# A change to a kernel

A Trainium2 kernel in raw Bass. Each change is traced through the code before it is run; then its result is given, and at the end why.

## The inputs

From the reference program:

~~~python
D_MODEL = 1024
BATCH = 1
SEQ = 256
DEPTH = 2
N_MIXERS = 2
N_CONV_LAYERS = (DEPTH + 1) // 2
N_MLA_LAYERS = DEPTH // 2
N_DENSE_LAYERS = (DEPTH + 1) // 2
N_MOE_LAYERS = DEPTH // 2
CONV_WIDTH = 3
N_HEADS = 8
QK_NOPE_DIM = 128
QK_ROPE_DIM = 64
QK_HEAD_DIM = QK_NOPE_DIM + QK_ROPE_DIM
V_HEAD_DIM = 128
Q_LORA_RANK = 384
KV_LORA_RANK = 256
ROPE_THETA = 10000.0
Q_BLOCK = 128
D_FF_DENSE = 2816
N_EXPERTS = 8
TOP_K = 2
D_FF_EXPERT = 2048
EPS = 1e-6
N_A_LAYERS = (DEPTH + N_MIXERS - 1) // N_MIXERS
N_B_LAYERS = DEPTH // N_MIXERS
ATTN_HEAD_DIM = 128
ATTN_HEADS = D_MODEL // ATTN_HEAD_DIM
MOBA_BLOCK = 256
MOBA_TOPK = 3
Q_CHUNK = 128
SSM_EXPAND = 2
SSM_D_INNER = SSM_EXPAND * D_MODEL
SSM_HEAD_DIM = 64
SSM_HEADS = SSM_D_INNER // SSM_HEAD_DIM
SSM_GROUPS = 8
SSM_HEADS_PER_GROUP = SSM_HEADS // SSM_GROUPS
SSM_STATE = 128
SSM_CONV = 4
SSM_CHUNK = 128
SSM_CONV_DIM = SSM_D_INNER + 2 * SSM_GROUPS * SSM_STATE
D_FF = 2816
_drawn_inputs = setup_inputs
def setup_inputs(seed=0):
    out = dict(first_inputs(seed))
    for name, value in second_inputs(seed + 1).items():
        if name != "x":
            out[name + "_2"] = value
    return out
def setup_inputs(seed=0):
    import zlib
    import numpy as np
    out = dict(_drawn_inputs(seed))
    spreads = {}
    factors = {'mla_q_a_norm': 8.0,
     'mla_kv_a_norm': 5.093,
     'mla_q_norm': 8.0,
     'mla_k_norm': 6.369,
     'attn_q_norm_2': 5.921,
     'attn_k_norm_2': 6.226,
     'ssm_conv_b_2': 3.164,
     'ffn2_norm_2': 5.463,
     'ssm_d_2': 2.784,
     'ssm_norm_2': 10.627}
    for name, (base, spread) in spreads.items():
        noise = np.random.default_rng([zlib.crc32(name.encode()), seed]).standard_normal(out[name].shape)
        drawn = base * np.exp(spread * noise) if base else spread * noise
        out[name] = __import__('jax').numpy.asarray(drawn.astype(out[name].dtype))
    for name, factor in factors.items():
        out[name] = (out[name] * factor).astype(out[name].dtype)
    return out
~~~

## The kernel

This version passes the check below. Parts that the changes do not touch are left out, as marked.

~~~python
import itertools
import numpy as np
import concourse.bass as bass
from concourse import mybir
from concourse.alu_op_type import AluOpType as ALU
from contextlib import ExitStack
F32 = mybir.dt.float32
F32R = mybir.dt.float32r
I32 = mybir.dt.int32
ACT = mybir.ActivationFunctionType
AX = mybir.AxisListType
P = 128
# ... lines 13 to 16 left out
RAW = 6
SPLIT = 3
SLAB = 2048
# ... lines 20 to 22 left out
EXPERTS = 8
# ... lines 24 to 43 left out
def program(nc, a, out):
    ctx = ExitStack()
    with ctx:
        def sb(name, shape, dt=F32):
            return ctx.enter_context(nc.sbuf_tensor(name, shape, dt))
        def sem(name):
            return ctx.enter_context(nc.semaphore(name))
        raw = sb("raw", [P, RAW, SLAB])
        whi = sb("whi", [P, SPLIT, SLAB], F32R)
        wlo = sb("wlo", [P, SPLIT, SLAB], F32R)
        raw_full = [sem(f"raw_full{n}") for n in range(RAW)]
# ... lines 55 to 60 stand in the diff
        actB_hi = sb("actB_hi", [P, KT, SEQ], F32R)
        actB_lo = sb("actB_lo", [P, KT, SEQ], F32R)
        hT_hi = sb("hT_hi", [P, 2 * SEQ], F32R)
        hT_lo = sb("hT_lo", [P, 2 * SEQ], F32R)
        h_tok = sb("h_tok", [P, NT, FC])
# ... lines 66 to 75 left out
        n_half = sb("n_half", [P, 64])
# ... lines 77 to 86 left out
        gates = sb("gates", [P, NT, EXPERTS])
# ... lines 88 to 126 left out
        class Stage:
            def __init__(self, kind, kw):
# ... lines 129 to 132 left out
                self.scale, self.experts, self.gates = kw.get("scale"), kw.get("experts"), kw.get("gates")
# ... lines 134 to 140 left out
                self.norm_next = self.ffn_next = self.opened = None
        stages = []
        count = dict(slab=0, tp=0, hi=0, x=0, chunk=0, norm=0)
        def stage(kind, slabs=0, tp=0, hi=0, x=0, chunk=0, norm=0, **kw):
            f = Stage(kind, kw)
            for k, n in zip(("slab", "tp", "hi", "x", "chunk", "norm"), (slabs, tp, hi, x, chunk, norm)):
                count[k] += n
            stages.append(f)
        def ffn_stage(C, scale, experts=1, gates=None):
            stage("ffn", slabs=3 * C * experts, tp=C * experts, hi=C * experts, x=2 * experts, chunk=C * experts,
                  C=C, scale=scale, experts=experts, gates=gates,
                  fn=sum(f.kind == "ffn" and f.gates is None for f in stages))
        def norm_stage(gain, deferred=True):
            stage("norm", tp=4, hi=4, norm=1, gain=gain, deferred=deferred,
                  dm=sum(f.kind == "norm" and not f.deferred for f in stages))
        def norm_bank(f, b):
            return gu[:, b - 2] if f.m == 0 and b >= 2 else tp[:, (f.u0 + b) % 2]
        def out_stage(act):
            stage("out", slabs=4, x=2, act=act)
        conv_lo = sem("conv_lo")
        A, B = (actA_hi, actA_lo), (actB_hi, actB_lo)
        def conv_mixer():
            norm_stage((V_MIX, 0), deferred=False)
            stage("conv_in", slabs=12)
            out_stage(B)
        def latent_mixer():
            norm_stage((V_MIX, 8))
            stage("mla", slabs=14, tp=3, hi=3, x=2)
        def block_attention_mixer():
            norm_stage((V_MIX2, 0))
            stage("moba", slabs=16, x=2)
        def experts_mixture():
            norm_stage((V_FFN, 8))
            stage("router")
            ffn_stage(F_EXPERT // FC, None, EXPERTS, gates)
        def state_space_mixer():
            norm_stage((V_MIX2, 8))
            stage("ssm", slabs=33, tp=20, hi=12, x=2)
        def swiglu(gain, scale):
            norm_stage(gain)
            ffn_stage(D_FF // FC, scale)
# ... lines 182 to 205 left out
        (ml_tables, ml_down, ml_keys, ml_evac, ml_squared, ml_summed, ml_rstd, ml_ready, ml_transposed, ml_staged, ml_turned,
         ml_rstaged, ml_scores, ml_bias, ml_exp, ml_prob, ml_probT, ml_probcopy, ml_values, ml_ohi, ml_olo, ml_half,
         ml_gain) = [sem("ml_" + n) for n in (
             "tables", "down", "keys", "evac", "squared", "summed", "rstd", "ready", "transposed", "staged", "turned",
# ... lines 210 to 245 left out
        stages_used = stages
        for before, f, after in zip([None] + stages[:-1], stages, stages[1:] + [None]):
# ... lines 248 to 252 left out
        for f, after in zip(stages, stages[3:]):
            f.after_next = after.kind
        for f, after, next_after in zip(stages, stages[1:], stages[2:]):
            if f.gates is not None:
                f.norm_next, f.ffn_next = after, next_after
                after.opened = next_after.opened = True
# ... lines 259 to 261 left out
        slab_width = [w for f in stages for w in WIDTHS.get(f.kind, [SLAB] * (3 * f.C * f.experts if f.kind == "ffn" else 0))]
# ... lines 263 to 354 left out
        def mb_before(table, at):
            return sum(g < at for g in table)
# ... lines 357 to 372 left out
        def used(e, base, k, i=0, per=0):
            e.wait_ge(slab_used, base + k + 1 + SPLIT + RAW * i + RAW * per)
# ... lines 375 to 394 left out
            for k in range(2 + 6 * trips, 3 * C):
                fn(k, 0, 0)
        def ffn_kind(f, k, ex):
            if k < 2:
                return ("up_a", "up_b")[k], 0
# ... lines 400 to 405 stand in the diff
        hT_spare = [v[:, 2 * P:4 * P] for v in (hT_hi, hT_lo)]
        def each_expert(e, fn):
            def body(ex, first, last, pair):
                for k in range(2, 3 * (F_EXPERT // FC) + (0 if last else 2)):
                    fn(k, ex, first, last, pair)
# ... lines 411 to 425 left out
        def _(sp):
            def load(s, slot, width):
                sp.wait_ge(slab_split, s + 1)
                sp.dma_start(raw[:, slot, 0:width], slab_of(s, width)).then_inc(raw_full[slot], 16)
            def slab_of(s, width):
                return a["slabs"][s if isinstance(s, int) else bass.ds(s, 1)].rearrange(
                    "p n -> p n" if isinstance(s, int) else "o p n -> (o p) n")[:, 0:width]
            def ffn_loads(f):
                def at(k, i, ex):
                    load(f.s0 + k + 6 * i + 3 * f.C * ex, (f.s0 + k) % RAW, SLAB)
# ... lines 436 to 438 left out
            for f in stages_used:
                if f.kind == "ffn":
                    ffn_loads(f)
                else:
                    for n, width in enumerate(WIDTHS.get(f.kind, [])):
                        load(f.s0 + n, (f.s0 + n) % RAW, width)
# ... lines 445 to 450 left out
        def _(pool):
            def root(f):
                pool.wait_ge(norm_sum, 2 * (f.m + 1))
                pool.tensor_scalar(n_ms[:, f.m, :], n_sum[:, f.m, :], 1.0 / D, EPS, ALU.mult, ALU.add)
                pool.drain()
                pool.tensor_tensor(n_rstd[:, f.m, :], n_ms[:, f.m, :], n_half[:, 0:NT], ALU.pow).then_inc(norm_rstd, 1)
# ... lines 457 to 470 left out
            pool.memset(n_half[:, :], -0.5)
            pool.drain()
            if not stages_used[0].deferred:
                root(stages_used[0])
# ... lines 475 to 498 left out
            for f in stages_used:
                if f.kind == "router":
# ... lines 501 to 503 left out
                    pool.memset(r_tri, 1.0)
                    pool.iota(iota_i, pattern=[[1, P]], base=0, channel_multiplier=0)
                    pool.drain()
                    pool.tensor_copy(iota, iota_i)
# ... lines 508 to 513 stand in the diff
                    for t in range(NT):
                        for n in range(2):
                            pool.indirect_dma_start(y_back[t][n], None, y_rows[:, :],
                                                    bass.IndirectOffsetOnAxis(ap=back_row[:, 2 * t + n:2 * t + n + 1], axis=0),
                                                    bounds_check=(EXPERTS - 1) * P - 1, oob_is_err=False).then_inc(y_gathered, 16)
                if f.kind == "ssm":
# ... lines 520 to 528 left out
                    for g in range(GROUPS):
                        pool.wait_ge(sd_sq, 2 * (g + 1))
                        ss, rstd = [v.rearrange("p (t g) -> p t g", t=NT)[:, :, g] for v in (qk_ss[:, 0, :], qk_rstd[:, 0, :])]
                        pool.tensor_scalar(ss, ss, 1.0 / (D_INNER // GROUPS), EPS, ALU.mult, ALU.add)
                        pool.drain()
                        pool.tensor_tensor(rstd, ss, n_half[:, 0:NT], ALU.pow).then_inc(sd_root, 1)
# ... lines 535 to 565 left out
                if f.kind == "moba":
                    for n in range(4):
                        w, at = n % 2, slice(8 * (n // 2), 8 * (n // 2) + 8)
                        pool.wait_ge(mb_summed, n + 1)
                        if w == 0:
                            pool.tensor_scalar(qk_ss[:, 0, at], qk_ss[:, 0, at], HEAD * EPS, None, ALU.add)
                        else:
                            pool.tensor_scalar(qk_ss[:, 1, at], qk_ss[:, 1, at], 1.0 / HEAD, EPS, ALU.mult, ALU.add)
                        pool.drain()
                        pool.tensor_tensor(qk_rstd[:, w, at], qk_ss[:, w, at], n_half[:, 0:8], ALU.pow).then_inc(mb_rstd, 1)
                elif f.kind == "mla":
                    pool.wait_ge(lat_sum, 4)
                    pool.tensor_scalar(lat_ss[:, 1, :], lat_ss[:, 1, :], 1.0 / KV_RANK, EPS, ALU.mult, ALU.add)
                    pool.tensor_scalar(rope_key_mean[:, :], rope_key_ss[:, :], 1.0 / (QK_NOPE + QK_ROPE), EPS, ALU.mult, ALU.add)
                    pool.drain()
                    pool.tensor_tensor(lat_rstd[:, 1, :], lat_ss[:, 1, :], n_half[:, 0:NT], ALU.pow).then_inc(lat_root, 1)
                    pool.wait_ge(lat_sum, 6)
                    pool.tensor_scalar(lat_ss[:, 0, :], lat_ss[:, 0, :], 1.0 / Q_RANK, EPS, ALU.mult, ALU.add)
                    pool.drain()
                    pool.tensor_tensor(lat_rstd[:, 0, :], lat_ss[:, 0, :], n_half[:, 0:NT], ALU.pow).then_inc(lat_root, 1)
                    for n in range(6):
# ... lines 587 to 589 left out
                        if w == 0:
                            pool.tensor_scalar(qk_ss[:, 0, at], qk_ss[:, 0, at], (QK_NOPE + QK_ROPE) * EPS, None, ALU.add)
                            pool.drain()
                        pool.tensor_tensor(qk_rstd[:, w, at], qk_ss[:, w, at], n_half[:, 0:8 if w else 4], ALU.pow
                                           ).then_inc(ml_rstd, 1)
        @block.scalar
        def _(act):
            def split_hi(base, k, i, per):
                n0 = base + k
                act.wait_ge(raw_full[n0 % RAW], 16 * (n0 // RAW + 1) + 16 * i + 16 * per)
                act.wait_ge(slab_used, n0 + 1 + RAW * i + RAW * per)
                w = slab_width[n0]
                act.activation(whi[:, n0 % SPLIT, 0:w], raw[:, n0 % RAW, 0:w], ACT.Copy).then_inc(slab_hi, 1)
# ... lines 603 to 608 stand in the diff
                else:
                    act.wait_ge(x_ready, f.x0)
                for t in range(NT if f.deferred else 1):
                    act.activation(hn[:, t], x[:, t], ACT.Square, accum_out=n_sum[:, f.m, t:t + 1]).then_inc(norm_sum, 1)
            def norm_hi(f, bs):
                v, g0 = f.gain
                for b in bs:
                    act.wait_ge(tp_full, f.u0 + b + 1)
                    for j in range(2):
                        r = act.activation(actA_hi[:, 2 * b + j, :], norm_bank(f, b)[:, j * SEQ:(j + 1) * SEQ],
                                           ACT.Copy, scale=col(v, g0 + 2 * b + j))
                    r.then_inc(tp_hi, 1)
            def norm_early(f):
                if f is not None:
                    norm_hi(f, (0, 1))
            def norm_late(f):
                if f is not None:
                    norm_hi(f, (2, 3))
            def norm_squares(f):
                if f is not None:
# ... lines 629 to 639 left out
                        squares(f)
            def ffn(f, opening=False, rest=False):
                C = f.C
                def t_hi(c, i, ex, to=hT):
                    act.wait_ge(tp_full, f.u0 + c + 1 + 2 * i + C * ex)
# ... lines 645 to 650 stand in the diff
                        norm_squares(f.before)
                    if k == 1:
                        act.wait_ge(norm_rstd, f.m)
                    if kind == "up_b":
                        act.wait_ge(gu_half, f.c0 + c + 1 + 2 * i + C * ex)
                        act.activation(silu_g[:, 0, :], gu[:, 0, 0:FC], ACT.Silu,
                                       scale=n_rstd[:, f.m - 1, 0:1]).then_inc(gu_silu, 1)
                        used(act, f.s0, k, i, C // 2 * ex)
                        act.activation(silu_g[:, 1, :], gu[:, 1, 0:FC], ACT.Silu,
                                       scale=n_rstd[:, f.m - 1, 1:2]).then_inc(gu_silu, 1)
# ... lines 661 to 664 left out
                    elif kind == "down" and k == 3 * C - 1:
                        norm_early(f.after)
                positions(act, f, at, opening, rest)
            def opening(f, one_tile):
                norm(f.norm_next)
                ffn(f.ffn_next, opening=True)
            def first_silu(f):
                act.wait_ge(gu_half, f.c0 + 1)
                act.activation(silu_g[:, 0, :], gu[:, 0, 0:FC], ACT.Silu, scale=n_rstd[:, f.m - 1, 0:1]).then_inc(gu_silu, 1)
                used(act, f.s0, 1)
                act.activation(silu_g[:, 1, :], gu[:, 1, 0:FC], ACT.Silu, scale=n_rstd[:, f.m - 1, 1:2]).then_inc(gu_silu, 1)
            def routed(f):
                C = f.C
                v, g0 = V_FFN, KT
                def operand(q, kt, odd, base=2):
# ... lines 680 to 682 left out
                    r = act.activation(o[:, kt * P:(kt + 1) * P], acc[in_pair(kt, odd, base)], ACT.Copy, scale=col(v, g0 + kt))
                    if kt % 2 and odd:
                        r.then_inc(xg_hi_done, 1)
                def odd_operand():
                    act.drain()
                    act.activation(xg_hi[1], xg_odd, ACT.Copy).then_inc(odd_hi_done, 1)
                def result(e, odd):
                    act.wait_ge(y_stored, 16 * e)
                    act.activation(y_out[odd], acc[:, 0:2, :].rearrange("p b n -> p (b n)"), ACT.Copy).then_inc(yg_hi_done, 1)
# ... lines 692 to 694 left out
                def last_result(n):
# ... lines 696 to 699 left out
                    act.activation(yg_hi[:, 512 * n:512 * n + 512], acc[:, n], ACT.Copy).then_inc(yg_hi_done, 1)
                def at(k, ex, first, last, pair):
                    kind, c = ffn_kind(f, k, ex)
# ... lines 703 to 712 left out
                    t = 0 if first and k == 2 else c + 1 if kind == "down" and k != 3 * C - 1 else None
                    if t is not None:
                        act.wait_ge(tp_full, f.u0 + t + 1 + C * ex)
                        bank = tp[:, (f.u0 + t) % 2]
                        if t == 1 and last:
                            act.activation(put, bank[:, 2 * P:4 * P], ACT.Copy)
                        to = hT_spare if last and t == C - 1 else hT
                        act.activation(to[0][:, 0:2 * P], bank[:, 0:2 * P], ACT.Copy).then_inc(tp_hi, 1)
# ... lines 721 to 733 left out
            def mla(f):
                def positions_of(n):
                    return range(ML_AT[n], ML_AT[n] + (6 if n in (5, 6, 8, 9) else 8))
                def down_copied(c):
                    used(act, f.s0, 2 * c + 1)
                    bank, cs = ((gu, slice(Q_RANK, DOWN)), (acc, slice(0, Q_RANK)))[c]
                    for t in range(NT):
                        r = act.activation(mla_dn[:, t, cs], bank[:, t, 0:cs.stop - cs.start], ACT.Copy,
                                           scale=n_rstd[:, f.m - 1, t:t + 1])
                    r.then_inc(ml_down, 1)
                def latent_hi(b):
                    act.wait_ge(tp_full, f.u0 + b + 1)
                    for j in range(2 if b < 2 else 1):
                        kt = 6 + j if b == 0 else 2 * (b - 1) + j
                        v = col(V_KVA, j) if b == 0 else col(V_QA, kt)
                        r = act.activation((actB_hi if b == 0 else actA_hi)[:, kt, :],
                                           tp[:, (f.u0 + b) % 2, j * SEQ:(j + 1) * SEQ], ACT.Copy, scale=v)
# ... lines 751 to 760 left out
                def keys_copied(quad):
                    act.wait_ge(ml_keys, quad + 1)
                    act.wait_ge(lat_root, 1)
                    for t in range(NT):
                        r = act.activation(ml_k[quad][:, t].rearrange("p h n -> p (h n)"), ml_bank(4 * quad, t), ACT.Copy,
                                           scale=lat_rstd[:, 1, t:t + 1])
# ... lines 767 to 771 left out
                def values_copied(quad):
                    used(act, f.s0, 4 + 3 * quad)
                    for t in range(NT):
                        r = act.activation(ml_v[:, t, 512 * quad:512 * (quad + 1)], ml_bank(4 * quad + 1, t), ACT.Copy,
                                           scale=lat_rstd[:, 1, t:t + 1])
                    r.then_inc(ml_evac, 1)
                def queries_copied(pair):
# ... lines 779 to 782 left out
                    for t in range(NT):
                        r = act.activation(v[:, t], ml_bank(4 * quad + 2 + odd, t)[:, 0:384], ACT.Copy,
                                           scale=lat_rstd[:, 0, t:t + 1])
# ... lines 786 to 803 left out
                def staged(h):
# ... lines 805 to 808 left out
                    act.activation(ml_qkT[h % 2][:, SEQ:], ml_T[:, SEQ:], ACT.Copy).then_inc(ml_staged, 1)
                def exponents(h):
# ... lines 811 to 813 left out
                    for t in range(NT):
                        cs = slice(t * P, (2 * t + 1) * P)
                        r = act.activation(ml_p[h % 2][:, cs], ml_S[h % 2][:, cs], ACT.Exp, bias=s_neg[:, h, t:t + 1],
                                           scale=ml_stat(qk_rstd, 0, h, t), accum_out=s_sum[:, h, t:t + 1])
                    r.then_inc(ml_exp, 1)
                def probs_copied(h):
# ... lines 820 to 822 left out
                    act.activation(ml_pT[h % 3], ml_Pb[:, 0:384], ACT.Copy).then_inc(ml_probcopy, 1)
                def values_hi(h):
                    act.wait_ge(ml_values, h + 1)
                    act.activation(actB_hi[:, h, :], ml_T[:, 0:SEQ], ACT.Copy).then_inc(ml_ohi, 1)
# ... lines 827 to 882 left out
            def moba(f):
# ... lines 884 to 896 left out
                def staged(h):
# ... lines 898 to 900 left out
                    act.activation(mb_qkT[h % 2], mb_T, ACT.Copy).then_inc(mb_staged, 1)
                def exponents(h):
# ... lines 903 to 905 left out
                    for t in range(NT):
                        cs = slice(t * P, (2 * t + 1) * P)
                        r = act.activation(mb_p[:, cs], mb_S[h % 2][:, cs], ACT.Exp, bias=s_neg[:, h, t:t + 1],
                                           scale=mb_stat(qk_rstd, 0, h, t), accum_out=s_sum[:, h, t:t + 1])
                    r.then_inc(mb_exp, 1)
                def probs_copied(h):
# ... lines 912 to 914 left out
                    act.activation(mb_pT[h % 5], mb_P[:, 0:384], ACT.Copy).then_inc(mb_probcopy, 1)
                def values_hi(h):
                    act.wait_ge(mb_values, h + 1)
                    act.activation(actB_hi[:, h, :], mb_T[:, 0:SEQ], ACT.Copy).then_inc(mb_ohi, 1)
# ... lines 919 to 940 left out
            def ssm(f):
# ... lines 942 to 965 left out
                def step_exp(n):
# ... lines 967 to 979 left out
                    act.activation(m_buf[t], m_buf[t], ACT.Exp, scale=-1.0).then_inc(sd_exp, 1)
                    if n < 14:
                        rows_from(n + 2)
                def step_state(n):
                    act.wait_ge(sd_y, n + 1)
                    act.activation(state, gu[:, 0, 256:512], ACT.Copy).then_inc(sd_st, 1)
# ... lines 986 to 991 left out
                def group_hi(b):
# ... lines 993 to 995 left out
                    for j in range(2):
                        r = act.activation(hi_t[:, (2 * b + j) % KT, :], tp[:, 1, j * SEQ:(j + 1) * SEQ],
                                           ACT.Copy, scale=col(V_SNORM, 2 * b + j))
# ... lines 999 to 1012 left out
                act.activation(dt_heads, dt_psum, ACT.Copy).then_inc(dt_copied, 1)
                for p in range(16):
# ... lines 1015 to 1018 left out
                    for b in range(2):
                        r = act.activation(cv_x[p % 2][:, b * SEQ:(b + 1) * SEQ], banks6[p % 3][:, b * SEQ:(b + 1) * SEQ],
                                           ACT.Copy, scale=col(V_SCONV, 32 * (TAPS - 1) + 2 * p + b))
# ... lines 1022 to 1024 left out
                    if p == 1:
                        act.wait_ge(dt_ready, 1)
                        act.activation(dt_exp, dt_abs, ACT.Exp, scale=-1.0).then_inc(dt_e, 1)
                    if p == 8:
                        act.wait_ge(cum_full, 1)
                        act.activation(dt_heads, cum_T, ACT.Copy).then_inc(cum_copied, 1)
# ... lines 1031 to 1060 left out
            def tables():
                act.wait_ge(masks_ready, 2)
                act.activation(ident_r[:, :], ident[:, :], ACT.Copy)
                act.activation(later_r[:, :], aux2[:, 0:P], ACT.Copy)
                act.wait_ge(router_loaded, 16)
                act.activation(router_hi[:, :], router_w[:, :], ACT.Copy).then_inc(router_split, 1)
# ... lines 1067 to 1072 left out
            if not stages_used[0].deferred:
                squares(stages_used[0])
            ahead(0, -2)
            norm(stages_used[0])
            ahead(0, -1)
            for f in stages_used[1:]:
                if f is tables_at:
                    tables()
                if f.kind == "norm":
                    if not f.opened:
                        norm(f)
                elif f.kind == "router":
# ... lines 1085 to 1088 left out
                    act.activation(logits_T, acc[0:EXPERTS, 0, 0:SEQ], ACT.Copy).then_inc(router_copied, 1)
                    act.wait_ge(norm_rstd, f.m)
                    act.activation(rows_hi[:, 0, :], x[:, 0, :], ACT.Copy, scale=n_rstd[:, f.m - 1, 0:1]).then_inc(rows_hi_done, 1)
                    act.wait_ge(router_shift, 1)
                    act.activation(rt[1], rt[0], ACT.Exp).then_inc(router_exp, 1)
                    act.activation(rows_hi[:, 1, :], x[:, 1, :], ACT.Copy, scale=n_rstd[:, f.m - 1, 1:2]).then_inc(rows_hi_done, 1)
# ... lines 1095 to 1102 left out
                elif f.kind == "conv_in":
                    for n in range(12):
                        ahead(f.s0, n)
                        g = n // 3
                        if n % 3 == 0:
                            used(act, f.s0, n)
                            act.activation(cT, banks6[n % 3], ACT.Copy).then_inc(conv_c, 1)
                        if n % 3 == 2:
                            act.wait_ge(conv_g, g + 1)
                            act.activation(actB_hi[:, 2 * g:2 * g + 2, :].rearrange("p b n -> p (b n)"), gT,
                                           ACT.Copy).then_inc(conv_hi, 1)
# ... lines 1114 to 1117 left out
                elif f.kind == "ffn" and f.gates is not None:
                    one_tile_or_all(act, lambda: (routed(f), opening(f, True)),
                                    lambda: (act.sem_inc(y_stored, 16 * EXPERTS), ffn(f, rest=True), opening(f, False)))
                elif f.kind == "ffn":
                    ffn(f, rest=f.opened)
        @block.vector
        def _(dve):
            dve.memset(zero_r[:, :].bitcast(F32), 0.0).then_inc(zero_ready, 1)
            def split_lo(base, k, i, per):
                n0 = base + k
                dve.wait_ge(slab_hi, n0 + 1 + RAW * i + RAW * per)
                w = slab_width[n0]
                dve.tensor_tensor(wlo[:, n0 % SPLIT, 0:w], raw[:, n0 % RAW, 0:w], whi[:, n0 % SPLIT, 0:w].bitcast(F32),
                                  ALU.subtract).then_inc(slab_split, 1)
# ... lines 1132 to 1137 stand in the diff
                    dve.wait_ge(slab_hi, n0 + 1 + RAW * per)
                r = dve.tensor_tensor(wlo[:, n0 % SPLIT, hs], raw[:, n0 % RAW, hs], whi[:, n0 % SPLIT, hs].bitcast(F32),
                                      ALU.subtract)
                if half:
                    r.then_inc(slab_split, 1)
# ... lines 1143 to 1151 left out
            def norm_early(f):
                if f is not None:
                    norm_lo(f, (0, 1))
            def norm_late(f):
                if f is not None:
# ... lines 1157 to 1175 left out
            def add_half(n, source, scale=1.0):
                for t in range(NT):
                    xs = x[:, t, n * 512:(n + 1) * 512]
                    r = dve.scalar_tensor_tensor(xs, source(t), scale if isinstance(scale, float) else scale(t), xs,
                                                 ALU.mult, ALU.add)
                r.then_inc(x_ready, 1)
            def ffn(f, opening=False, rest=False):
                C = f.C
                def t_lo(c, i, ex, to=hT):
                    dve.wait_ge(tp_hi, f.h0 + c + 1 + 2 * i + C * ex)
                    dve.tensor_tensor(to[1], tp[:, (f.u0 + c) % 2], to[0].bitcast(F32),
                                      ALU.subtract).then_inc(tp_read, 1)
                def at(k, i, ex):
                    kind, c = ffn_kind(f, k, ex)
# ... lines 1190 to 1196 stand in the diff
                    if kind == "up_b":
                        for t in range(NT):
                            dve.wait_ge(gu_silu, 2 * (f.c0 + c) + 1 + t + 4 * i + 2 * C * ex)
                            dve.scalar_tensor_tensor(h_tok[:, t, :], gu[:, t, FC:2 * FC], n_rstd[:, f.m - 1, t:t + 1],
                                                     silu_g[:, t, :], ALU.mult, ALU.mult).then_inc(gu_read, 1)
# ... lines 1202 to 1206 left out
                    if f.gates is not None and c == C - 1:
                        used(dve, f.s0, k, i, C // 2 * ex)
                        for n in range(2):
                            add_half(n, lambda t: acc[:, 2 * t + n], lambda t: f.gates[:, t, bass.ds(ex, 1)])
                    if ends_with(f, k, ex):
                        t_lo(C - 1, 0, ex, hT_last)
                    elif k == 3 * C - 1 and f.gates is None:
                        dve.wait_ge(acc_half, f.fn + 1)
                        add_half(0, lambda t: acc[:, 2 * t], f.scale)
                        norm_early(f.after)
                        used(dve, f.s0, k)
                        add_half(1, lambda t: acc[:, 2 * t + 1], f.scale)
                        if at_end:
                            ahead(f.s0, k)
                positions(dve, f, at, opening, rest)
            def mla(f):
# ... lines 1223 to 1232 left out
                def rotated(w, v, out, heads):
# ... lines 1234 to 1242 left out
                    return dve.tensor_tensor(out[:, :, :, half:], by_cos[:, :, :, half:], by_sin[:, :, :, half:], ALU.add)
# ... lines 1244 to 1246 left out
                def keys_summed(quad):
                    dve.wait_ge(ml_squared, 3 * quad + 1)
                    ss = qk_ss[:, 1, 8 * quad:8 * quad + 8]
                    dve.tensor_reduce(ss, ml_square.rearrange("p (g n) -> p g n", n=HEAD), AX.X, ALU.add)
                    dve.drain()
                    ss = ss.rearrange("p (t h) -> p t h", t=NT)
                    dve.scalar_tensor_tensor(ss, ss, 1.0 / (QK_NOPE + QK_ROPE),
                                             rope_key_mean[:, :].unsqueeze(2).broadcast_to([P, NT, 4]), ALU.mult, ALU.add
# ... lines 1255 to 1261 left out
                def queries_summed(pair):
                    quad, odd = pair // 2, pair % 2
                    dve.wait_ge(ml_squared, 3 * quad + 2 + odd)
                    dve.tensor_reduce(qk_ss[:, 0, 4 * pair:4 * pair + 4],
                                      ml_square[:, 0:768].rearrange("p (g n) -> p g n", n=QK_NOPE + QK_ROPE), AX.X,
                                      ALU.add).then_inc(ml_summed, 1)
# ... lines 1268 to 1271 left out
                def maxima(h):
# ... lines 1273 to 1275 left out
                    for t in range(NT):
                        v = ml_S[h % 2][:, t * P:(2 * t + 1) * P]
                        dve.tensor_tensor_reduce(v, v, causal[:, (1 - t) * P:], 1.0, -3e38, ALU.add, ALU.max,
# ... lines 1279 to 1299 left out
                for n in range(14):
                    for g in range(ML_AT[n], ML_AT[n] + (6 if n in (5, 6, 8, 9) else 8)):
# ... lines 1302 to 1338 left out
                        if g in ML_SPLIT_LO:
                            ahead(f.s0, ML_SPLIT_LO.index(g))
# ... lines 1341 to 1345 left out
            def moba(f):
# ... lines 1347 to 1350 left out
                def summed(w, quad):
                    dve.wait_ge(mb_squared, 2 * quad + w + 1)
                    dve.tensor_reduce(qk_ss[:, w, 8 * quad:8 * quad + 8], mb_square.rearrange("p (g n) -> p g n", n=HEAD), AX.X,
                                      ALU.add).then_inc(mb_summed, 1)
# ... lines 1355 to 1479 left out
            def routed(f):
# ... lines 1481 to 1496 left out
                def add_back(t, n):
                    dve.wait_ge(y_gathered, 16 * 2 * NT)
                    dve.drain()
                    dve.scalar_tensor_tensor(x[:, t], y_back[t][n], back_gate[:, t, n:n + 1], x[:, t],
                                             ALU.mult, ALU.add).then_inc(x_ready, (EXPERTS - 1) * NT // 4 + (t + n == 0) * 2)
# ... lines 1502 to 1546 left out
            def router(f):
# ... lines 1548 to 1590 left out
                dve.tensor_tensor(sel.rearrange("p (t e) -> p t e", t=NT), one1, one2, ALU.add).then_inc(route_sel, 1)
# ... lines 1592 to 1791 left out
            def tables():
# ... lines 1793 to 1817 left out
                dve.tensor_scalar(a1, a1, float(np.pi / 2), None, ALU.add).then_inc(angles, 1)
# ... lines 1819 to 1821 left out
            dve.memset(vT[:, :, 0:2], 0.0).then_inc(slab_split, RAW)
# ... lines 1823 to 1828 left out
            for f in stages_used[1:]:
# ... lines 1830 to 1842 left out
                elif f.kind == "conv_in":
                    for n in range(12):
# ... lines 1845 to 1847 left out
                        if n % 3 == 1:
# ... lines 1849 to 1852 left out
                            for b in range(2):
# ... lines 1854 to 1857 left out
                                for j in (1, 2):
                                    dve.drain()
                                    dve.scalar_tensor_tensor(cv, vT[:, b, j:j + SEQ], col(V_CONV, j * KT + kt), cv,
                                                             ALU.mult, ALU.add)
# ... lines 1862 to 1879 left out
                elif f.kind == "ffn" and f.gates is not None:
                    one_tile_or_all(dve, lambda: (routed(f), opening(f, True)),
                                    lambda: (rows_chosen(), ffn(f, rest=True), dve.wait_ge(y_gathered, 16 * 2 * NT), opening(f, False)))
                elif f.kind == "ffn":
                    ffn(f, rest=f.opened)
        @block.tensor
        def _(pe):
            def wait_slab(base, k, i=0, per=0):
                pe.wait_ge(slab_split, base + k + 1 + RAW + RAW * i + RAW * per)
# ... lines 1889 to 1918 left out
            def norm_early(f):
                if f is not None:
                    norm_T(f, (0, 1))
            def norm_late(f):
                if f is not None:
# ... lines 1924 to 1931 left out
            def rows_slab(f, n, aT_hi, aT_lo, kts, width, banks, start, stop, first=False, between=None):
                sl = (f.s0 + n) % SPLIT
                w = [z[:, sl, 0:len(kts) * width].rearrange("p (k n) -> p k n", n=width) for z in (whi, wlo)]
# ... lines 1935 to 1943 left out
                return r.then_inc(slab_used, 1)
            def first_cols_slab(f, bank, aT_hi, aT_lo):
                sl = f.s0 % SPLIT
                w_hi, w_lo = [z[:, sl].rearrange("p (k n) -> p k n", n=2 * P) for z in (whi, wlo)]
# ... lines 1948 to 1959 left out
                return r.then_inc(slab_used, 1)
            def cols_slab(f, n, bank, aT_hi, aT_lo, first=False):
                sl = (f.s0 + n) % SPLIT
                w = [z[:, sl].rearrange("p (k n) -> p k n", n=2 * P) for z in (whi, wlo)]
# ... lines 1964 to 1972 left out
                return r.then_inc(slab_used, 1)
            def ffn(f, opening=False, rest=False):
# ... lines 1975 to 1981 left out
                                             h_tok[:, t, j * P:(j + 1) * P], ident[:, :])
                    r.then_inc(tp_full, 1)
                def at(k, i, ex):
                    kind, c = ffn_kind(f, k, ex)
                    per = C // 2 * ex
# ... lines 1987 to 1992 stand in the diff
                        h_hi, h_lo = hT_last if ends_with(f, k - 1, ex) else hT
                        if f.gates is not None and c == 0:
                            pe.wait_ge(x_ready, f.x0 + 2 * ex)
                        for n in range(2):
                            ns = slice(n * 512, (n + 1) * 512)
                            for j in range(2):
# ... lines 1999 to 2002 left out
                                for t in range(NT):
                                    cs = slice((2 * j + t) * P, (2 * j + t + 1) * P)
                                    r = three(acc[:, 2 * t + n], h_hi[:, cs], h_lo[:, cs],
                                              w[0][:, j, ns], w[1][:, j, ns],
                                              f.gates is not None and c == 0 and j == 0, last and j == 1)
                            if last and n == 0 and f.gates is None:
                                r.then_inc(acc_half, 1)
                        r.then_inc(slab_used, 1)
                        return
                    w = [z[:, sl].rearrange("p (k n) -> p k n", k=4) for z in (whi, wlo)]
# ... lines 2013 to 2036 left out
                    r.then_inc(slab_used, 1)
                    if kind == "up_a" and k:
                        transposes(c - 1, i, ex)
                    if k == 1:
                        if f.gates is None:
                            pe.wait_ge(x_ready, f.x0)
                        for b in range(4 if f.gates is None else 0):
# ... lines 2044 to 2046 left out
            def mla(f):
# ... lines 2048 to 2127 left out
                def down(n):
                    sl, width = (f.s0 + n) % SPLIT, KV_RANK + QK_ROPE if n < 2 else Q_RANK
                    w = [z[:, sl, 0:4 * width].rearrange("p (k n) -> p k n", n=width) for z in (whi, wlo)]
                    if n == 2:
                        pe.wait_ge(x_ready, f.x0)
                    for j in range(4):
# ... lines 2134 to 2138 left out
                        for t in range(NT):
# ... lines 2140 to 2142 left out
                            if j == 3 and t == 1:
                                r.then_inc(slab_used, 1)
                        if n == 2 and j == 2:
                            latents_T(0)
                def keys_values(n):
                    quad, sl = n // 7, (f.s0 + n) % SPLIT
                    w = [z[:, sl].rearrange("p (k n) -> p k n", k=2) for z in (whi, wlo)]
                    for part in range(2):
# ... lines 2151 to 2154 left out
                        for j in range(2):
                            for t in range(NT):
# ... lines 2157 to 2159 left out
                                if j == 1 and t == 1:
                                    r.then_inc(slab_used if part else ml_keys, 1)
# ... lines 2162 to 2166 left out
                def queries(n):
# ... lines 2168 to 2170 left out
                    for kt in range(3):
                        for t in range(NT):
# ... lines 2173 to 2175 left out
                            if kt == 2 and t == 1:
                                r.then_inc(slab_used, 1)
                            head_steps(ML_AT[n] + 2 * kt + t)
                def out_part(n, half):
# ... lines 2180 to 2182 left out
                    for j in range(2):
                        kt = 2 * (n - 10) + j
                        pe.wait_ge(ml_olo, kt + 1)
                        for t in range(NT):
# ... lines 2187 to 2189 left out
                            if j and t:
                                if half:
                                    r.then_inc(slab_used, 1)
# ... lines 2193 to 2210 left out
            def moba(f):
# ... lines 2212 to 2260 left out
                def projected(n):
# ... lines 2262 to 2267 left out
                    for j in range(4):
# ... lines 2269 to 2273 left out
                        for t in range(NT):
# ... lines 2275 to 2277 left out
                            if j == 3 and t == 1:
                                r.then_inc(slab_used, 1)
                            head_steps(8 * n + 2 * j + t)
                def out_part(n, half, beats=False):
# ... lines 2282 to 2284 left out
                    for j in range(2):
                        kt = 2 * (n - 12) + j
                        for t in range(NT):
# ... lines 2288 to 2290 left out
                            if beats:
                                if not half and j and t:
                                    r.then_inc(slab_used, 1)
# ... lines 2294 to 2313 left out
                out_part(14, 1).then_inc(slab_used, 1)
                norm_early(f.after)
                out_part(15, 1).then_inc(slab_used, 1)
            def first_chunk(f, k, t, kts):
# ... lines 2318 to 2324 left out
                if kts[-1] == 3 and t:
                    r.then_inc(slab_used, 1)
# ... lines 2327 to 2389 left out
            def routed(f):
# ... lines 2391 to 2414 left out
                def at(k, ex, first, last, pair):
# ... lines 2416 to 2429 left out
                    if kind == "down":
# ... lines 2431 to 2434 left out
                        at_end = last and c == C - 1
                        h_hi, h_lo = hT_spare if at_end else hT
                        for a, b in itertools.product(range(2), range(2)):
# ... lines 2438 to 2441 left out
                            if at_end and j:
                                r.then_inc(slab_used if n else y_half, 1)
                            if last and c == C - 2 and (j, n) == (0, 1):
                                transposes(C - 1, ex, odd, last)
                        if not at_end:
                            r.then_inc(slab_used, 1)
                        if k != 3 * C - 1 and not (last and c == C - 2):
                            transposes(c + 1, ex, odd, last)
                    else:
# ... lines 2451 to 2458 left out
                        r.then_inc(slab_used, 1)
# ... lines 2460 to 2469 left out
            def ssm(f):
# ... lines 2471 to 2539 left out
                def rows(n, act, kts, banks, start, stop, step, groups=None):
                    sl = (f.s0 + n) % SPLIT
                    w = [z[:, sl].rearrange("p (k n) -> p k n", n=512) for z in (whi, wlo)]
                    for j, kt in enumerate(kts):
# ... lines 2544 to 2549 left out
                        for t in range(NT):
# ... lines 2551 to 2553 left out
                            if j == 3 and t == 1:
                                r.then_inc(slab_used, 1)
# ... lines 2556 to 2574 left out
                r.then_inc(slab_used, 1)
# ... lines 2576 to 2611 left out
            pe.sem_inc(slab_used, SPLIT)
# ... lines 2613 to 2615 left out
            for f in stages_used:
# ... lines 2617 to 2619 left out
                elif f.kind == "conv_in":
                    pe.wait_ge(slab_hi, 1)
# ... lines 2622 to 2669 left out
def slabs(v):
# ... lines 2671 to 2685 left out
    def ffn(*experts):
# ... lines 2687 to 2749 left out
~~~

## The check

Each version is built for the chip and then run in the instruction-level simulator with its race detector on. The run must end, and the outputs must be finite and agree with the reference within bounds. A version can fail by a data race, a semaphore race, a deadlock, NaN or inf, wrong values, a read of memory that it has not written, or a refusal by the build. The simulator fills memory that was never written with NaN and refuses most reads of bytes that still belong to an earlier tile. The race detector takes semaphore waits and drains, with what follows from them, as order. Queue order serves between TensorE's matmuls and transposes, except in the row-tile case below; on another engine it does not order a compute instruction's write after an earlier compute instruction's read, whatever the distance. It also counts as data races, when nothing orders them, two engines on one PSUM bank and 32-partition quadrant, reads included; two matmuls from different row tiles of one tiling mode into one bank and quadrant; and two Pool instructions in which different Q7 cores both read or both write the same 16 partitions, the cores being counted from each operand's start partition. A wait on an engine's compute instruction covers its earlier compute instructions. Most reads of SBUF or PSUM bytes last written under another tensor's name are refused, padding included.

## Change 1, to the kernel above

~~~diff
--- before.py
+++ after.py
@@ -55,6 +55,9 @@
         slab_hi = sem("slab_hi")
         slab_split = sem("slab_split")
         slab_used = sem("slab_used")
+        passed = sb("passed", [P, 1])
+        down_neg = sem("down_neg")
+        down_lo = [sem("down_lo%d" % n) for n in range(2)]
         x = sb("x", [P, NT, D])
         actA_hi = sb("actA_hi", [P, KT, SEQ], F32R)
         actA_lo = sb("actA_lo", [P, KT, SEQ], F32R)
@@ -400,6 +403,12 @@
             if k == 3 * f.C - 1 and isinstance(ex, int) and ex == f.experts - 1:
                 return "down", f.C - 1
             return (("up_a", (k + 1) // 3), ("up_b", k // 3), ("down", (k - 4) // 3))[(k - 2) % 3]
+        def by_transfer(f):
+            return f.kind == "ffn" and f.gates is None and not f.opened
+        def downs_before(f):
+            return sum(g.C for g in stages_used[:stages_used.index(f)] if by_transfer(g))
+        def down_of(f, k):
+            return ffn_kind(f, k, 0)[1] if by_transfer(f) and ffn_kind(f, k, 0)[0] == "down" else None
         def ends_with(f, k, ex):
             return k == 3 * f.C - 2 and isinstance(ex, int) and ex == f.experts - 1
         hT, hT_last = (hT_hi[:, :], hT_lo[:, :]), [v[:, 6:8, :].rearrange("p k n -> p (k n)") for v in A]
@@ -508,6 +517,13 @@
                     pool.affine_select(out=r_tri, in_=r_tri, compare_op=ALU.is_ge, fill=0.0, base=0, pattern=[[1, P]],
                                        channel_multiplier=-1)
                     pool.drain().then_inc(route_const, 1)
+                if by_transfer(f):
+                    for c in range(f.C):
+                        k = 3 * f.C - 1 if c == f.C - 1 else 3 * c + 4
+                        n = downs_before(f) + c + 1
+                        pool.wait_ge(down_neg, n)
+                        pool.dma_start(wlo[:, (f.s0 + k) % SPLIT, :], a["slabs"][f.s0 + k],
+                                       accum_op=ALU.add).then_inc(down_lo[(n - 1) % 2], 16)
                 if f.kind == "ffn" and f.gates is not None:
                     pool.wait_ge(back_ready, 1)
                     pool.wait_ge(y_stored, 16 * EXPERTS)
@@ -603,6 +619,11 @@
             def ahead(base, k, i=0, per=0):
                 if base + k + 2 < total_slabs:
                     split_hi(base, k + 2, i, per)
+            def negated(f, k, i):
+                n0 = f.s0 + k
+                act.wait_ge(raw_full[n0 % RAW], 16 * (n0 // RAW + 1) + 16 * i)
+                act.wait_ge(slab_used, n0 + 1 + RAW * i)
+                act.activation(wlo[:, n0 % SPLIT, :], raw[:, n0 % RAW, :], ACT.Copy, scale=-1.0).then_inc(down_neg, 1)
             def squares(f):
                 if f.x0 == 0:
                     act.wait_ge(x_loaded, 16 * NT)
@@ -645,6 +666,8 @@
                     act.activation(to[0], tp[:, (f.u0 + c) % 2], ACT.Copy).then_inc(tp_hi, 1)
                 def at(k, i, ex):
                     kind, c = ffn_kind(f, k, ex)
+                    if k + 2 < 3 * C and down_of(f, k + 2) is not None:
+                        negated(f, k + 2, i)
                     ahead(f.s0, k, i, C // 2 * ex)
                     if k == 0:
                         norm_late(f.before)
@@ -1132,6 +1155,10 @@
             def ahead(base, k, i=0, per=0):
                 if base + k + 2 < total_slabs:
                     split_lo(base, k + 2, i, per)
+            def remainder_by_transfer(f, k, i):
+                dve.wait_ge(slab_hi, f.s0 + k + 1 + RAW * i)
+                dve.wait_ge(down_neg, downs_before(f) + down_of(f, k) + 1 + 2 * i)
+                dve.tensor_copy(passed[:, :], n_half[:, 0:1]).then_inc(slab_split, 1)
             def half_ahead(base, k, per, half):
                 n0, hs = base + k + 2, slice(SLAB // 2 * half, SLAB // 2 * (half + 1))
                 if half == 0:
@@ -1190,7 +1217,9 @@
                     at_end = k == 3 * C - 1 and f.after is not None
                     if k == 0:
                         norm_late(f.before)
-                    if not at_end:
+                    if k + 2 < 3 * C and down_of(f, k + 2) is not None:
+                        remainder_by_transfer(f, k + 2, i)
+                    elif not at_end:
                         ahead(f.s0, k, i, C // 2 * ex)
                     if k == 1:
                         dve.wait_ge(norm_rstd, f.m)
@@ -1987,6 +2016,9 @@
                     wait_slab(f.s0, k, i, per)
                     sl = (f.s0 + k) % SPLIT
                     if kind == "down":
+                        if by_transfer(f):
+                            n = downs_before(f) + c
+                            pe.wait_ge(down_lo[n % 2], 16 * (n // 2 + 1 + i))
                         pe.wait_ge(tp_read, f.u0 + c + 1 + 2 * i + C * ex)
                         w = [z[:, sl].rearrange("p (j n) -> p j n", j=2) for z in (whi, wlo)]
                         last = c == C - 1
~~~

### Trace

1. The hunks in order.
 - Setup: new SBUF tensor `passed` [128,1], semaphores `down_neg` and `down_lo[0..1]`.
 - Helpers: `by_transfer`, `downs_before`, `down_of`.
 - Pool: waits `down_neg`, then an accumulating DMA from `a["slabs"]` into `wlo`, +16 on `down_lo`.
 - ACT: `negated` writes `wlo` = -raw, called before `ahead`.
 - DVE: `remainder_by_transfer` replaces the subtraction for down slabs and copies `n_half` into `passed`, +1 on `slab_split`.
 - PE: one more wait on `down_lo` before a down slab.

2. Which slabs are covered? `ffn_stage(D_FF // FC, scale)` gives C = 11 with FC = 256 (hT is 2 by SEQ), so 33 slabs. Downs c = 0..9 sit at k = 3c+4 = 4, 7, ..., 31, and c = 10 at k = 32. Pool uses `k = 3 * f.C - 1 if c == f.C - 1 else 3 * c + 4`, the same list. `down_of` takes it from `ffn_kind`: (4-2)%3 = 2 gives c 0, (31-2)%3 = 2 gives c 9, and 32 is the special case. These agree.

3. Can a repeated body mishandle k = 32? The leftover is `range(2 + 6 * trips, 3 * C)`, run with i = 0; the trip count is not printed. `ends_with` needs a literal k = 31, and DVE then calls `t_lo(C - 1, 0, ex, hT_last)`, so in the printed scheme 31 is in the leftover. Then 2 + 6*trips is at most 31, trips at most 4, and positions 26 to 32 are static. The call at k = 30 sees k+2 = 32 as down 10. In the repeated body k = 2..7, k+2 is 4..9, with downs at 4 and 7, as every trip has. Each trip adds 6 slabs and two downs. The helper counts close.

4. Values. ACT writes -raw into an F32R tensor, while `split_hi` writes raw into `whi` in the same dtype. The roundings mirror each other, so `wlo` holds -hi. The DMA adds raw, leaving raw-hi, which is what `ALU.subtract` gave. The Trainium skill says that an accumulate during DMA, and a cast, need GpSimd issue, and that a float32r destination is a cast; the issuer is `pool`. Its warning is that the accumulate reads its destination and writes it later, with nothing holding the bytes in between. The destination must therefore be quiet throughout. A row is 2048 elements, no more than the 2048 given for CCE on trn2. Whether cast and accumulate combine freely, the Trainium skill does not say.

5. Is the `wlo` slot quiet? `negated` waits `slab_used >= n0+1+RAW*i`; PE first adds SPLIT = 3, so slab n0-3, the previous owner of n0%3, has been consumed. For k = 4 that is k = 1. Pool waits `down_neg >= n`, the completion of this ACT write. DVE no longer writes `wlo` for this slab. The next writer, for n0+3, waits for this slab's `slab_used`, and PE reads it only after `down_lo`. For k = 31 and 32 the slots differ. Nothing touches the bytes during the read-modify-write.

6. Is raw held long enough? `load` of s waits `slab_split >= s+1`; with the initial RAW, slab s-6 must have been split. For a down slab DVE increments only after `slab_hi >= n0+1` and `down_neg >= downs_before + c + 1 + 2i`, so both ACT reads of raw have completed. The accumulate reads DRAM, not raw. The early `slab_split` thus does not release bytes still in use. PE's `wait_slab` still covers `whi`, because the DVE copy waited on `slab_hi`.

7. Does `down_lo` mix two transfers? Transfer number n0 = before + c uses parity n0%2 on both sides; Pool's n is one larger and uses (n-1)%2. PE expects 16*(n0//2+1+i). Values: n0 = 0 gives sem 0 at 16; 1 gives sem 1 at 16; 2 gives sem 0 at 32; 10 gives sem 0 at 96; n0 = 11 in a later stage gives sem 1 at 96. The Trainium skill warns that two DMAs in flight on one semaphore can fill each other's count. Transfer 2 (k = 10) needs `negated`, which waits for k = 7's use; PE reaches that after consuming k = 4, having waited for transfer 0. At the tail, transfer 10 (k = 32) needs k = 29 used, after transfer 8 at k = 28. Transfers 9 and 10 may overlap, but on different semaphores. One transfer per semaphore is in flight.

8. Does a wait cycle exist? ACT issues `negated` at k-2, with the same waits as `split_hi` for that slab. Pool then transfers; PE blocks at k. At k = 30 ACT needs slab 29 used, and PE at 29 needs nothing from 31 or 32. Pool is now occupied in this ffn until transfer 10, while ACT and DVE need `norm_rstd` of `f.m` at k = 1. The norm stage precedes its ffn in Pool's stage loop, but the deferred root call is in left-out lines. `norm_early(f.after)` uses column scales, and the following norm's rstd is asked for later. No cycle appears in printed lines.

9. Who writes `n_half` before DVE reads it? Pool does `memset(n_half, -0.5)`, drains, and increments `norm_rstd` from later instructions. DVE waits `norm_rstd` at k = 1, and the first copy comes at k = 2. All 64 columns are written, so column 0 holds data, and later accesses are reads only.

10. Is `passed` a race with itself? It is never read, so only write after write on DVE arises. For downs three slabs apart, the later copy waits `slab_hi` for k+3, which waits for slab k's use, which waits for the earlier copy's `slab_split`: ordered. For 31 and 32 the copies are issued at k = 29 and 30; the second waits for slab 29's use, which does not imply the first copy. No printed wait orders this pair, though both are on one in-order engine. The stated queue-order exception names a write after an earlier read; the bytes are read by nobody. The Trainium skill states the Vector queue is strict FIFO and the next op does not start until the pipe empties. A residual doubt stays.

11. Operands. `tensor_copy` is fp32 [128,1] to [128,1]; the ACT write goes to SBUF F32R as for `whi`; the DMA sides are both [128, 2048]. SBUF growth is a few bytes per partition.

12. Weighing. No certain fault was found. The riskiest new access is the accumulate into `wlo`, closed by `pool.wait_ge(down_neg, n)` before and `pe.wait_ge(down_lo[n % 2], ...)` after. Remaining doubts are the last two writes of `passed` and acceptance of an accumulate into F32R. The forecast is that it passes.

Verdict before the run: it passes the check (chance of passing: 69 in 100).

### Result

The version failed with a data race.

~~~text
RaceCondition: Single-core race (core 0)
WRITE(passed) without proper synchronization with prior op WRITE(passed) which is DVE instruction #153, but this WRITE is only synchronized with DVE instructions through #151.
Prior Instruction I-4323 : DVE TensorCopy wait:S[down_neg]>=10 out=[dt.float32@passed_set:[[1, 128], [1, 1]]] in=[dt.float32@n_half_set:[[64, 128], [1, 1]]]  update:S[slab_split]++1
Current Instruction I-4328 : DVE TensorCopy wait:S[down_neg]>=11 out=[dt.float32@passed_set:[[1, 128], [1, 1]]] in=[dt.float32@n_half_set:[[64, 128], [1, 1]]]  update:S[slab_split]++1
~~~

## Trying a fix

Step 10 left this as its residual doubt. The current write of `passed` waits for `down_neg` >= 11, the copy for k = 32; the prior one, DVE #153, waits for 10, k = 31. Order reaches only #151. A repair can supply order between adjacent copies; a drain covers every pair.

~~~diff
--- before.py
+++ after.py
@@ -1159,4 +1159,5 @@
                 dve.wait_ge(slab_hi, f.s0 + k + 1 + RAW * i)
                 dve.wait_ge(down_neg, downs_before(f) + down_of(f, k) + 1 + 2 * i)
+                dve.drain()
                 dve.tensor_copy(passed[:, :], n_half[:, 0:1]).then_inc(slab_split, 1)
             def half_ahead(base, k, per, half):
~~~

The drain stands between the copy for k = 31 and the copy for k = 32, so the second write of `passed` is ordered after the first; all other copies pass the same line. It waits for earlier DVE work only, which needs nothing from the later copy, and it leaves every semaphore count and the SBUF total as they were. What remains is a fault behind this one, in the accumulate's values or in the later stage that reuses `down_lo`. Chance of passing: 84 in 100.

The patched version passed the check.

The run confirms that a drain before the copy orders the two writes of `passed` for the detector, and that no fault of the build or simulator stood behind that one; the patched version was not run on a chip. It supplies the missing order but adds more than needed: `dve.drain()` stands before all eleven copies of a stage, though only the one for k = 32 lacked order. It changes no value that the kernel computes.

## Why change 1 failed

The deciding rule comes from the check's text: waits and drains are order, queue order serves between TensorE's matmuls and transposes, except in the row-tile case, and no such allowance is given for DVE. The message shows that queue order did not serve between these two writes, though nothing reads the bytes. The waits of the copy for k = 32 reach back only to the use of slab 29, because this down slab follows the one before it by one slab and not by three.

Before the change, `split_lo` wrote these two remainders into different slots of `wlo`, so adjacent slabs never shared a byte. A slot came back three slabs later, behind `slab_hi` and thus behind the earlier slab's use.

Only the checker objects: both writes store the same -0.5, nothing reads `passed`, and each increment of `slab_split` still arrives. A chip was not run.

The trace in hindsight. Step 10 found the exact pair and wrote "No printed wait orders this pair". It then leaned on "both are on one in-order engine" and on the pipe emptying between ops, and step 12 forecast a pass. It read the rule on a write after an earlier read as leaving two writes free.

It also passed over what the Trainium skill's page on VectorE warns of: the drain that follows each op is not a data-visibility fence, and a next op that is not held starts earlier. No explicit drain stood in `remainder_by_transfer`, so the finding was complete before the run.

Step 12's other doubt, the accumulate into F32R, is answered for build and simulator by the patched version, which keeps that transfer; a chip was not run. The counts in steps 2, 3, 5, 6 and 7 hold on recount.

To carry over. When an added Vector instruction writes a dummy buffer only to carry an increment, check the closest pair of its writes, here the special case at the end of the loop, for a wait or a drain that covers the earlier write. In this run, queue order on that engine did not serve between two such writes, even for bytes never read.
